# Normalises each 4096-element row to zero mean and unit variance

A Trainium2 kernel in Tile, and a series of changes to it. Each change is traced through the code, then its result is given.

The kernel views the input as 128 tiles of 128 partitions by 4 rows by 4096 columns and rotates them through three SBUF buffers `X[s]`; two tiles run before the hardware loops, 41 rounds of three inside them, and three after. The Sync queue loads and stores tiles, the Vector engine sums rows and forms `rstd` and `nbias`, and the Scalar engine computes squared deviations into `ss` and their scaled root into `std`, with the PSUM tile `junk` as a discarded output. Vector normalises rows 0 to 2 and the last 1024 columns of row 3 in place; Scalar normalises the first 3072 columns of row 3. Everything stands in one `tile_critical` block, so hand-written semaphores order it: `loaded` and `stored` for the DMAs, `means`, `stds` and `scaled` between the two engines, `own_v` and `own_a` within each engine, and `done[s]`, which collects five increments per tile before the store. Each semaphore is cleared by `take` once its full count for the tile has been reached.

## The reference

~~~python
import numpy as np
def setup_inputs():
    batch = 256
    channels = 256
    length = 4096
    return {
        "x": np.random.randn(batch, channels, length).astype(np.float32),
        "eps": np.float32(1e-5),
    }
def reference(x: np.ndarray, eps: np.float32) -> np.ndarray:
    mean = np.mean(x, axis=2, keepdims=True)
    var = np.var(x, axis=2, keepdims=True)
    return ((x - mean) / np.sqrt(var + eps)).astype(np.float32)
import numpy as _np_drawn
_drawn = setup_inputs
def setup_inputs():
    _np_drawn.random.seed(60284312)
    return _drawn()
~~~

## The kernel

This version passes the check below.

~~~python
from contextlib import ExitStack
import concourse.bass as bass
import concourse.tile as tile
from concourse import bass_utils, mybir
from concourse._compat import with_exitstack
@with_exitstack
def kernel_body(
    ctx: ExitStack,
    tc: tile.TileContext,
    x: bass.AP,
    eps: bass.AP,
    out: bass.AP,
):
    nc = tc.nc
    fp32 = mybir.dt.float32
    AX = mybir.AxisListType
    AF = mybir.ActivationFunctionType
    ALU = mybir.AluOpType
    P = 128
    K = 4
    BUFS = 3
    Q = 3072
    x_flat = x.flatten_outer_dims()
    out_flat = out.flatten_outer_dims()
    n, d = x_flat.shape
    assert n % (P * K) == 0 and d & (d - 1) == 0
    ntiles = n // (P * K)
    x_t = x_flat.rearrange("(t p k) d -> t p k d", p=P, k=K)
    out_t = out_flat.rearrange("(t p k) d -> t p k d", p=P, k=K)
    assert ntiles == 128
    pool = ctx.enter_context(tc.tile_pool(name="pool", bufs=1))
    psum = ctx.enter_context(tc.tile_pool(name="psum", bufs=1, space=bass.MemoryType.PSUM))
    eps_tile = pool.tile([P, 1], fp32)
    junk = psum.tile([P, d], fp32)
    X = [pool.tile([P, K, d], fp32, name=f"x{s}") for s in range(BUFS)]
    total, ss, std, rstd, nbias = (
        [pool.tile([P, K], fp32, name=f"{name}{s}") for s in range(BUFS)]
        for name in ("total", "ss", "std", "rstd", "nbias")
    )
    loaded = [nc.alloc_semaphore(f"loaded{s}") for s in range(BUFS)]
    stored = [nc.alloc_semaphore(f"stored{s}") for s in range(BUFS)]
    own_v = nc.alloc_semaphore("own_v")
    own_a = nc.alloc_semaphore("own_a")
    means = nc.alloc_semaphore("means")
    stds = nc.alloc_semaphore("stds")
    scaled = nc.alloc_semaphore("scaled")
    done = [nc.alloc_semaphore(f"done{s}") for s in range(BUFS)]
    ready = nc.alloc_semaphore("ready")
    issued = nc.alloc_semaphore("issued")
    def take(engine, sem, count):
        engine.wait_ge(sem, count)
        engine.sem_clear(sem)
    V, A, S, G = nc.vector, nc.scalar, nc.sync, nc.gpsimd
    def vector_tile(s):
        x = X[s]
        own = 0
        def mine(instruction):
            nonlocal own
            own += 1
            return instruction.then_inc(own_v, 1)
        take(V, loaded[s], 16)
        for r in range(K):
            V.reduce_sum(out=total[s][:, r : r + 1], in_=x[:, r, :], axis=AX.X).then_inc(means, 1)
        for b in range(0, K, 2):
            c = slice(b, b + 2)
            final = b == K - 2
            if final:
                take(V, stds, b // 2 + 1)
            else:
                V.wait_ge(stds, b // 2 + 1)
            mine(V.reciprocal(out=rstd[s][:, c], in_=std[s][:, c]))
            V.wait_ge(own_v, own)
            mine(V.scalar_tensor_tensor(
                out=nbias[s][:, c], in0=total[s][:, c], scalar=-1.0 / d, in1=rstd[s][:, c], op0=ALU.mult, op1=ALU.mult
            ))
            if final:
                take(V, own_v, own)
            else:
                V.wait_ge(own_v, own)
            if final:
                V.sem_inc(scaled, 1)
            for r in range(b, b + 2):
                c = slice(r, r + 1)
                f = slice(Q, d) if r == K - 1 else slice(0, d)
                V.tensor_scalar(
                    out=x[:, r, f], in0=x[:, r, f], scalar1=rstd[s][:, c], scalar2=nbias[s][:, c],
                    op0=ALU.mult, op1=ALU.add,
                ).then_inc(done[s], 1)
    def scalar_tile(s):
        x = X[s]
        last = K - 1
        own = 0
        def mine(instruction):
            nonlocal own
            own += 1
            return instruction.then_inc(own_a, 1)
        for r in range(K):
            c = slice(r, r + 1)
            if own:
                A.wait_ge(own_a, own)
            if r == last:
                take(A, means, K)
            else:
                A.wait_ge(means, r + 1)
            mine(A.activation(
                out=junk, in_=x[:, r, :], func=AF.Square, bias=total[s][:, c], scale=-float(d), accum_out=ss[s][:, c]
            ))
            if r % 2:
                c = slice(r - 1, r + 1)
                if r == last:
                    take(A, own_a, own)
                else:
                    A.wait_ge(own_a, own)
                A.activation(
                    out=std[s][:, c], in_=ss[s][:, c], func=AF.Sqrt, bias=eps_tile, scale=1.0 / d**3
                ).then_inc(stds, 1)
        c = slice(last, last + 1)
        take(A, scaled, 1)
        A.activation(
            out=x[:, last, :Q], in_=x[:, last, :Q], func=AF.Identity, bias=nbias[s][:, c], scale=rstd[s][:, c]
        ).then_inc(done[s], 1)
    def rows_of(ap, t):
        if isinstance(t, int):
            return ap[t]
        first, period, count, i = t
        ap = ap[first : first + period * (count - 1) + 1 : period]
        return ap[bass.ds(i, 1)].rearrange("o p k d -> p (o k) d")
    def store(s, t):
        take(S, done[s], K + 1)
        S.dma_start(out=rows_of(out_t, t), in_=X[s][:, :, :]).then_inc(stored[s], 16)
    def load(s, t, wait=True):
        if wait:
            take(S, stored[s], 16)
        S.dma_start(out=X[s][:, :, :], in_=rows_of(x_t, t)).then_inc(loaded[s], 16)
    last = ntiles - 1
    rounds = (ntiles - 5) // BUFS
    L0 = 2
    with tc.tile_critical():
        for t in range(BUFS):
            load(t, t, wait=False)
        store(0, 0)
        store(1, 1)
        load(0, 3)
        with S.Fori(0, rounds) as i:
            for t in range(L0, L0 + BUFS):
                store(t % BUFS, (t, BUFS, rounds, i))
                load((t + 2) % BUFS, (t + 2, BUFS, rounds, i))
        load(last % BUFS, last)
        store((last - 2) % BUFS, last - 2)
        store((last - 1) % BUFS, last - 1)
        store(last % BUFS, last)
        S.sem_inc(issued, 1)
        take(G, issued, 1)
        for s in range(BUFS):
            take(G, stored[s], 16)
        V.memset(eps_tile, eps).then_inc(ready, 1)
        vector_tile(0)
        vector_tile(1)
        with V.Fori(0, rounds) as i:
            for j in range(BUFS):
                vector_tile((L0 + j) % BUFS)
        vector_tile((last - 2) % BUFS)
        vector_tile((last - 1) % BUFS)
        vector_tile(last % BUFS)
        take(A, ready, 1)
        scalar_tile(0)
        scalar_tile(1)
        with A.Fori(0, rounds) as i:
            for j in range(BUFS):
                scalar_tile((L0 + j) % BUFS)
        scalar_tile((last - 2) % BUFS)
        scalar_tile((last - 1) % BUFS)
        scalar_tile(last % BUFS)
_INS = ['x', 'eps']
_OUTS = [((256, 256, 4096), 'float32')]
_NUMBERS = {'eps': 9.999999747378752e-06}
def kernel(**inputs):
    import numpy as _np
    import concourse.bacc as _bacc
    import concourse.tile as _tile
    from concourse import mybir as _mybir
    from concourse.bass_utils import run_bass_kernel_spmd as _run
    nc = _bacc.Bacc("TRN2", target_bir_lowering=False, num_devices=1)
    arrays, args = {}, []
    for name in _INS:
        if name in _NUMBERS:
            args.append(_NUMBERS[name])
            continue
        a = _np.ascontiguousarray(inputs[name])
        if a.dtype.kind in "iu":
            a = a.astype(_np.int64)
        arrays[f"in_{name}_dram"] = a
        args.append(nc.dram_tensor(f"in_{name}_dram", a.shape, _mybir.dt.from_np(a.dtype), kind="ExternalInput").ap())
    for i, (shape, dtype) in enumerate(_OUTS):
        dt = _mybir.dt.from_np(_np.dtype(dtype))
        args.append(nc.dram_tensor(f"out_{i}_dram", shape, dt, kind="ExternalOutput").ap())
    with _tile.TileContext(nc) as tc:
        kernel_body(tc, *args)
    r = _run(nc, [arrays], core_ids=[0])
    got = tuple(r.results[0][f"out_{i}_dram"] for i in range(len(_OUTS)))
    return got[0]
~~~

## The check

Each version is built for the chip and then run in the instruction-level simulator with its race detector on. The run must end, and the outputs must be finite and agree with the reference within bounds. A version can fail by a data race (a PSUM bank conflict among them), a semaphore race, a deadlock, NaN or inf, wrong values, a read of memory that it has not written, or a refusal by the build. The simulator fills memory that was never written with NaN and refuses most reads of bytes that still belong to an earlier tile. Tile gives a tile its slot at its first write; tiles of one tag take their slots in the order in which the code first writes them, while other ready work may be reordered; a deadlock over slots is found when the kernel is built.

## Change 1, to the kernel above

~~~diff
--- before.py
+++ after.py
@@ -82,35 +82,27 @@
             for r in range(b, b + 2):
                 c = slice(r, r + 1)
                 f = slice(Q, d) if r == K - 1 else slice(0, d)
-                V.tensor_scalar(
+                part = V.tensor_scalar(
                     out=x[:, r, f], in0=x[:, r, f], scalar1=rstd[s][:, c], scalar2=nbias[s][:, c],
                     op0=ALU.mult, op1=ALU.add,
-                ).then_inc(done[s], 1)
+                )
+        part.then_inc(done[s], 1)
     def scalar_tile(s):
         x = X[s]
         last = K - 1
-        own = 0
-        def mine(instruction):
-            nonlocal own
-            own += 1
-            return instruction.then_inc(own_a, 1)
         for r in range(K):
             c = slice(r, r + 1)
-            if own:
-                A.wait_ge(own_a, own)
             if r == last:
                 take(A, means, K)
             else:
                 A.wait_ge(means, r + 1)
-            mine(A.activation(
+            square = A.activation(
                 out=junk, in_=x[:, r, :], func=AF.Square, bias=total[s][:, c], scale=-float(d), accum_out=ss[s][:, c]
-            ))
+            )
             if r % 2:
+                square.then_inc(own_a, 1)
                 c = slice(r - 1, r + 1)
-                if r == last:
-                    take(A, own_a, own)
-                else:
-                    A.wait_ge(own_a, own)
+                take(A, own_a, 1)
                 A.activation(
                     out=std[s][:, c], in_=ss[s][:, c], func=AF.Sqrt, bias=eps_tile, scale=1.0 / d**3
                 ).then_inc(stds, 1)
@@ -126,7 +118,7 @@
         ap = ap[first : first + period * (count - 1) + 1 : period]
         return ap[bass.ds(i, 1)].rearrange("o p k d -> p (o k) d")
     def store(s, t):
-        take(S, done[s], K + 1)
+        take(S, done[s], 2)
         S.dma_start(out=rows_of(out_t, t), in_=X[s][:, :, :]).then_inc(stored[s], 16)
     def load(s, t, wait=True):
         if wait:
~~~

The change signals `done[s]` once per engine per tile, lowers the wait in `store` to 2, and keeps only one `own_a` increment and wait per pair of `Square` activations. Two things are to be checked: whether consecutive `Square` writes to `junk` are ordered without the removed waits, and whether each remaining increment of `own_a` and `done[s]` covers the earlier, unsignalled writes on its engine.

`junk` is one PSUM tile of 4096 fp32 words per partition, and every `Square` writes all of it. The `Square` for `r = 0` now carries no increment, because `square.then_inc(own_a, 1)` stands under `if r % 2:`. Between it and the `Square` for `r = 1` stands only `A.wait_ge(means, r + 1)`. That semaphore is raised by the Vector engine's `reduce_sum`, which in the first tile waits for nothing on the Scalar engine, so it can reach 2 before the first `Square` has ended. The Trainium skill's page "ScalarE: Activation LUTs" states that back-to-back activations overlap by about 93 ns. The second write of `junk` is therefore not ordered behind the first, already in the first tile.

At the second place the counts agree: `take(A, own_a, 1)` meets one increment per pair, and `done[s]` gets one from `part` and one from the `Identity`, which makes 2. Both queues are strict FIFO, so these later increments stand for the earlier writes.

No instruction reads `junk`, so the order of these two writes does not reach the output; the check's race detector still counts the two unordered writes.

Verdict: it fails with a data race.

Result: the version failed with a data race.

~~~text
RaceCondition: Single-core race (core 0)
WRITE(junk_62) without proper synchronization with prior op WRITE(junk_62) which is Activation instruction #1, but this WRITE is only synchronized with Activation instructions through #0.
Prior Instruction I-336 : ACT Activation wait:S[means]>=1 out=[dt.float32@junk_62_set:[[4096, 128], [1, 4096]], dt.float32@ss0_69_set:[[4, 128], [1, 1]]] in=[dt.float32@x0_63_set:[[16384, 128], [1, 4096]], dt.float32@total0_66_set:[[4, 128], [1, 1]], -4096, 0] func=ActivationFunctionType.Square 
Current Instruction I-338 : ACT Activation wait:S[means]>=2 out=[dt.float32@junk_62_set:[[4096, 128], [1, 4096]], dt.float32@ss0_69_set+1:[[4, 128], [1, 1]]] in=[dt.float32@x0_63_set+4096:[[16384, 128], [1, 4096]], dt.float32@total0_66_set+1:[[4, 128], [1, 1]], -4096, 0] func=ActivationFunctionType.Square  update:S[own_a]++1
~~~

## Change 2, to the kernel above

~~~diff
--- before.py
+++ after.py
@@ -82,10 +82,11 @@
             for r in range(b, b + 2):
                 c = slice(r, r + 1)
                 f = slice(Q, d) if r == K - 1 else slice(0, d)
-                V.tensor_scalar(
+                part = V.tensor_scalar(
                     out=x[:, r, f], in0=x[:, r, f], scalar1=rstd[s][:, c], scalar2=nbias[s][:, c],
                     op0=ALU.mult, op1=ALU.add,
-                ).then_inc(done[s], 1)
+                )
+        part.then_inc(done[s], 1)
     def scalar_tile(s):
         x = X[s]
         last = K - 1
~~~

The change moves the Vector engine's `done[s]` increment from each `tensor_scalar` to the last one of the tile. Two things are to be checked: whether that increment covers the writes to `X[s]` of the three earlier `tensor_scalar` instructions, and whether the increments that `done[s]` receives per tile reach the count that `take(S, done[s], K + 1)` in `store` waits for.

The four `tensor_scalar` instructions of a tile stand on the Vector queue in row order, and `part` ends up holding the last, row 3's `slice(Q, d)`. The Trainium skill's page "PSUM — Partial Sum Buffer" calls the VectorE queue strict FIFO, so the increment on `part` stands for the three earlier writes to `X[s]` as well. This place holds.

`done[s]` now receives 1 from `part` and 1 from the Scalar engine's `Identity`, so 2 per tile, while `take(S, done[s], K + 1)` waits for 5. Sync issues the three opening loads and stops in `store(0, 0)` with `done[0]` at 2.

Vector and Scalar work through slots 0, 1 and 2 on those loads. Vector then enters slot 0 again and waits in `take(V, loaded[s], 16)`, on a semaphore it cleared earlier; the next 16 come from `load(0, 3)`, which stands behind `store(0, 0)`. Scalar waits for `means` at 1 from that same Vector tile, so it cannot add to `done[0]` either. Sync waits for Scalar and Vector, Scalar for Vector, and Vector for Sync.

Verdict: it deadlocks.

Result: the version deadlocked.

~~~text
DeadlockException: Deadlock detected!
simulate(): machine quiescent with 7 timeline(s) still parked — deadlock:
  Core 0: SP waits for ACT, ACT waits for DVE, DVE waits for SP.
  The program has branches, so an instruction said to be still to come may never run.
  Core 0: SP is stuck at I-87 (ISA, kernel.py:52): done0 (Sem111) is 2 and must be >= 5. ACT I-419 (Activation, kernel.py:120) would add 1, but comes 12 instructions after I-401, where ACT is stuck; 3 more instructions would add to it.
  Core 0: ACT is stuck at I-401 (Activation, kernel.py:106): means (Sem108) is 0 and must be >= 1. DVE I-195 (TensorReduce, kernel.py:63) adds 1 on each pass of its loop, and DVE is stuck in that loop at I-217; 23 more instructions would add to it.
[cut]
~~~

## Change 3, to the kernel above

~~~diff
--- before.py
+++ after.py
@@ -31,6 +31,10 @@
     pool = ctx.enter_context(tc.tile_pool(name="pool", bufs=1))
     psum = ctx.enter_context(tc.tile_pool(name="psum", bufs=1, space=bass.MemoryType.PSUM))
     eps_tile = pool.tile([P, 1], fp32)
+    F = nc.vector.BN_STATS_FMAX
+    chunks = d // F
+    stats = pool.tile([P, chunks, nc.vector.BN_STATS_DIM], fp32)
+    mv = [pool.tile([P, nc.vector.BN_AGGR_DIM], fp32, name=f"mv{s}") for s in range(BUFS)]
     junk = psum.tile([P, d], fp32)
     X = [pool.tile([P, K, d], fp32, name=f"x{s}") for s in range(BUFS)]
     total, ss, std, rstd, nbias = (
@@ -46,11 +50,16 @@
     scaled = nc.alloc_semaphore("scaled")
     done = [nc.alloc_semaphore(f"done{s}") for s in range(BUFS)]
     ready = nc.alloc_semaphore("ready")
+    started = nc.alloc_semaphore("started")
     issued = nc.alloc_semaphore("issued")
     def take(engine, sem, count):
         engine.wait_ge(sem, count)
         engine.sem_clear(sem)
     V, A, S, G = nc.vector, nc.scalar, nc.sync, nc.gpsimd
+    def column(r):
+        return (r + 1) % K
+    def columns(*rows):
+        return slice(column(rows[0]), column(rows[-1]) + 1)
     def vector_tile(s):
         x = X[s]
         own = 0
@@ -58,67 +67,97 @@
             nonlocal own
             own += 1
             return instruction.then_inc(own_v, 1)
-        take(V, loaded[s], 16)
-        for r in range(K):
-            V.reduce_sum(out=total[s][:, r : r + 1], in_=x[:, r, :], axis=AX.X).then_inc(means, 1)
-        for b in range(0, K, 2):
-            c = slice(b, b + 2)
-            final = b == K - 2
-            if final:
-                take(V, stds, b // 2 + 1)
+        def settle(clear=False):
+            if clear:
+                take(V, own_v, own)
             else:
-                V.wait_ge(stds, b // 2 + 1)
+                V.wait_ge(own_v, own)
+        def sum_of(r):
+            V.reduce_sum(out=total[s][:, columns(r)], in_=x[:, r, :], axis=AX.X).then_inc(means, 1)
+        def scales(c, final=False):
             mine(V.reciprocal(out=rstd[s][:, c], in_=std[s][:, c]))
-            V.wait_ge(own_v, own)
+            settle()
             mine(V.scalar_tensor_tensor(
                 out=nbias[s][:, c], in0=total[s][:, c], scalar=-1.0 / d, in1=rstd[s][:, c], op0=ALU.mult, op1=ALU.mult
             ))
-            if final:
-                take(V, own_v, own)
-            else:
-                V.wait_ge(own_v, own)
-            if final:
-                V.sem_inc(scaled, 1)
-            for r in range(b, b + 2):
-                c = slice(r, r + 1)
-                f = slice(Q, d) if r == K - 1 else slice(0, d)
-                V.tensor_scalar(
-                    out=x[:, r, f], in0=x[:, r, f], scalar1=rstd[s][:, c], scalar2=nbias[s][:, c],
-                    op0=ALU.mult, op1=ALU.add,
-                ).then_inc(done[s], 1)
+            settle(final)
+        def normalise(r, f):
+            c = columns(r)
+            V.tensor_scalar(
+                out=x[:, r, f], in0=x[:, r, f], scalar1=rstd[s][:, c], scalar2=nbias[s][:, c],
+                op0=ALU.mult, op1=ALU.add,
+            ).then_inc(done[s], 1)
+        take(V, loaded[s], 16)
+        V.sem_inc(started, 1)
+        sum_of(0)
+        sum_of(1)
+        for f in range(chunks):
+            part = V.bn_stats(out=stats[:, f, :], in_=x[:, 2, f * F : (f + 1) * F])
+        mine(part)
+        settle()
+        V.bn_aggr(out=mv[s], in_=stats).then_inc(means, 1)
+        V.wait_ge(stds, 1)
+        scales(columns(3, 0))
+        V.sem_inc(scaled, 1)
+        normalise(3, slice(0, d))
+        take(V, stds, 3)
+        c, e = columns(1), columns(2)
+        mine(V.reciprocal(out=rstd[s][:, columns(1, 2)], in_=std[s][:, columns(1, 2)]))
+        settle()
+        mine(V.scalar_tensor_tensor(
+            out=nbias[s][:, c], in0=total[s][:, c], scalar=-1.0 / d, in1=rstd[s][:, c], op0=ALU.mult, op1=ALU.mult
+        ))
+        mine(V.scalar_tensor_tensor(
+            out=nbias[s][:, e], in0=mv[s][:, 0:1], scalar=-1.0, in1=rstd[s][:, e], op0=ALU.mult, op1=ALU.mult
+        ))
+        settle(True)
+        V.sem_inc(scaled, 1)
+        normalise(1, slice(0, d))
+        normalise(2, slice(0, Q))
     def scalar_tile(s):
         x = X[s]
-        last = K - 1
         own = 0
         def mine(instruction):
             nonlocal own
             own += 1
             return instruction.then_inc(own_a, 1)
-        for r in range(K):
-            c = slice(r, r + 1)
-            if own:
-                A.wait_ge(own_a, own)
-            if r == last:
-                take(A, means, K)
-            else:
-                A.wait_ge(means, r + 1)
+        def square(r):
+            c = columns(r)
             mine(A.activation(
                 out=junk, in_=x[:, r, :], func=AF.Square, bias=total[s][:, c], scale=-float(d), accum_out=ss[s][:, c]
             ))
-            if r % 2:
-                c = slice(r - 1, r + 1)
-                if r == last:
-                    take(A, own_a, own)
-                else:
-                    A.wait_ge(own_a, own)
-                A.activation(
-                    out=std[s][:, c], in_=ss[s][:, c], func=AF.Sqrt, bias=eps_tile, scale=1.0 / d**3
-                ).then_inc(stds, 1)
-        c = slice(last, last + 1)
-        take(A, scaled, 1)
+        def root(c, clear=False):
+            if clear:
+                take(A, own_a, own)
+            else:
+                A.wait_ge(own_a, own)
+            A.activation(
+                out=std[s][:, c], in_=ss[s][:, c], func=AF.Sqrt, bias=eps_tile, scale=1.0 / d**3
+            ).then_inc(stds, 1)
+        def normalise(r, f):
+            c = columns(r)
+            A.activation(
+                out=x[:, r, f], in_=x[:, r, f], func=AF.Identity, bias=nbias[s][:, c], scale=rstd[s][:, c]
+            ).then_inc(done[s], 1)
+        take(A, started, 1)
+        mine(A.activation(out=junk, in_=x[:, K - 1, :], func=AF.Identity, accum_out=total[s][:, columns(K - 1)]))
+        A.wait_ge(own_a, own)
+        square(K - 1)
+        A.wait_ge(own_a, own)
+        A.wait_ge(means, 1)
+        square(0)
+        root(columns(3, 0))
+        A.wait_ge(means, 2)
+        square(1)
+        root(columns(1), True)
+        take(A, means, 3)
         A.activation(
-            out=x[:, last, :Q], in_=x[:, last, :Q], func=AF.Identity, bias=nbias[s][:, c], scale=rstd[s][:, c]
-        ).then_inc(done[s], 1)
+            out=std[s][:, columns(2)], in_=mv[s][:, 1:2], func=AF.Sqrt, bias=eps_tile, scale=1.0
+        ).then_inc(stds, 1)
+        A.wait_ge(scaled, 1)
+        normalise(0, slice(0, d))
+        take(A, scaled, 2)
+        normalise(2, slice(Q, d))
     def rows_of(ap, t):
         if isinstance(t, int):
             return ap[t]
~~~

The change computes row 2's statistics with `bn_stats` and `bn_aggr`, row 3's sum on the Scalar engine, and redistributes the normalisation with reordered statistics columns. Two things are to be checked: whether the single increment on the last `bn_stats` orders every write of `stats` before `bn_aggr`, and whether the counts and clears of `started`, `means`, `stds` and `scaled` match across engines in every tile.

Each `bn_stats` writes its own slice `stats[:, f, :]`, and `mine(part)` puts an increment on the last one. `settle()` waits for `own_v` at 1 before `bn_aggr`. The Trainium skill's page "PSUM — Partial Sum Buffer" calls the VectorE queue strict FIFO, so that completion covers the earlier slices. The next tile rewrites `stats` only after `take(V, stds, 3)`; Scalar posts the third increment after `take(A, means, 3)`, whose third comes from `bn_aggr`.

Per tile, `started` gets 1 and is taken at 1. `means` gets two sums and `bn_aggr`: 3, taken at 3. `stds` gets two `root` calls and the `mv` root: 3, taken at 3. `scaled` gets 2, taken at 2. Vector starts its next tile after taking `stds`, when Scalar has already cleared `started` and `means`. Its next `scaled` needs a fresh `stds`, which Scalar posts after `take(A, scaled, 2)`; that take needs the second `scaled`, which Vector raises after `take(V, stds, 3)` has cleared `stds`.

Vector overwrites row 3 after `stds` reaches 1, behind Scalar's reads waited on `own_a`. Three Vector and two Scalar normalisations give `done[s]` its 5.

Verdict: it passes the check.

Result: the version passed the check.

## Change 4, to the kernel above

~~~diff
--- before.py
+++ after.py
@@ -126,7 +126,7 @@
         ap = ap[first : first + period * (count - 1) + 1 : period]
         return ap[bass.ds(i, 1)].rearrange("o p k d -> p (o k) d")
     def store(s, t):
-        take(S, done[s], K + 1)
+        take(S, done[s], 2)
         S.dma_start(out=rows_of(out_t, t), in_=X[s][:, :, :]).then_inc(stored[s], 16)
     def load(s, t, wait=True):
         if wait:
~~~

The change lowers the count of `done[s]` that `store` waits for before clearing it from `K + 1` to 2. Two things are to be checked: whether `done[s]` at 2 means that every write to `X[s]` for the tile has finished before the DMA reads it, and whether no increment for that tile can arrive at or after the `sem_clear` in `take`.

Five instructions write the normalised tile into `X[s]`, each with `.then_inc(done[s], 1)`: four `tensor_scalar` on Vector and one `Identity` on Scalar. With `b = 0` Vector normalises rows 0 and 1. Only afterwards, with `b = 2`, does it form the second pair's scales, raise `scaled` and normalise rows 2 and 3; the `Identity` waits behind `take(A, scaled, 1)`. So the first two increments are those of rows 0 and 1.

At `done[0]` equal to 2 Sync passes `take(S, done[s], 2)` and issues the store, which reads all of `X[s][:, :, :]`. Vector's `tensor_scalar` on row 2 has waited for `stds` and `own_v`, never for `stored[0]`, so it can write row 2 while the DMA reads it. The first tile's store thus races with that write and can send out rows 2 and 3 unnormalised.

The second place fails too: three increments remain after the count of 2, and nothing orders them before `sem_clear`. Left over, they would let the slot's next store pass early. The write of row 2 comes first on the Vector queue, ahead of its own increment, so the race on `X[0]` is met in the first tile.

Verdict: it fails with a data race.

Result: the version failed with a data race.

~~~text
RaceCondition: Single-core race (core 0)
WRITE(x0_63) without proper synchronization with prior op READ(x0_63) that updates stored0 to 16, but this WRITE only waited on stored0 >= 0. The prior op is SDMA packets on HWDGE queue of SP (qSPDynamicHW) engines 0,1,2,3,4,5,6,7,8,9,10,11,12,13,14,15 (#3 on engine 0).
Prior Instruction I-88 :  SP DMACopy out=[dt.float32@out_0_dram_set:[[16384, 128], [1, 16384]]] in=[dt.float32@x0_63_set:[[16384, 128], [1, 16384]]] queue=qSPDynamicHW mode=Copy oob_is_err=True cce_op=AluOpType.bypass single_packet=False ant_dge_precooked=True  update:S[stored0]+=16
[cut]
~~~
